# A change to a kernel

A Trainium2 kernel in Tile. Each change is traced through the code before it is run; then its result is given, and at the end why.

## The inputs

From the reference program:

~~~python
D_MODEL = 1024
BATCH = 1
SEQ = 512
DEPTH = 1
DEC_BATCH = 1
DEC_SEQ = 1024
PAST_LEN = 128
N_FOURIER_GROUPS = 4
FOURIER_GROUP_DIM = 128
FOURIER_WIDTH = N_FOURIER_GROUPS * FOURIER_GROUP_DIM
N_RET_HEADS = 8
RET_QK_DIM = 64
RET_V_DIM = 128
RET_QK_WIDTH = N_RET_HEADS * RET_QK_DIM
RET_V_WIDTH = N_RET_HEADS * RET_V_DIM
CHUNK = 128
ROPE_THETA = 10000.0
D_FF = 2816
CONV_WIDTH = 3
NORM_EPS = 1e-6
GN_EPS = 1e-5
IN_SPLITS = [FOURIER_WIDTH, RET_QK_WIDTH, RET_QK_WIDTH, RET_V_WIDTH, RET_V_WIDTH, D_MODEL, D_MODEL]
IN_WIDTH = sum(IN_SPLITS)
kernel_name = "hybrid_fnet_retention_convglu_encoder"
_drawn_inputs = setup_inputs
def setup_inputs(seed: int = 0) -> dict:
    key = jax.random.key(seed)
    ks = jax.random.split(key, 16)
    f32 = jnp.float32
    gamma0 = 1.0 - 2.0 ** (-5.0 - np.arange(N_RET_HEADS, dtype=np.float32))
    logit0 = jnp.asarray(np.log(gamma0 / (1.0 - gamma0)).astype(np.float32))
    decay_logit = logit0[None, None, :] + 0.05 * jax.random.normal(ks[7], (DEPTH, 2, N_RET_HEADS), f32)
    return {
        "x_prompt": jax.random.normal(ks[0], (BATCH, SEQ, D_MODEL), f32),
        "x_sample": jax.random.normal(ks[1], (DEC_BATCH, DEC_SEQ, D_MODEL), f32),
        "norm1_g": 1.0 + 0.02 * jax.random.normal(ks[2], (DEPTH, D_MODEL), f32),
        "w_in": jax.random.normal(ks[3], (DEPTH, D_MODEL, IN_WIDTH), f32) * D_MODEL ** -0.5,
        "w_four_proj": jax.random.normal(ks[4], (DEPTH, FOURIER_WIDTH, D_MODEL), f32) * FOURIER_WIDTH ** -0.5,
        "w_ret_proj": jax.random.normal(ks[5], (DEPTH, RET_V_WIDTH, D_MODEL), f32) * RET_V_WIDTH ** -0.5,
        "w_out": jax.random.normal(ks[6], (DEPTH, D_MODEL, D_MODEL), f32) * D_MODEL ** -0.5,
        "ret_decay_logit": decay_logit,
        "norm2_g": 1.0 + 0.02 * jax.random.normal(ks[8], (DEPTH, D_MODEL), f32),
        "w_up": jax.random.normal(ks[9], (DEPTH, D_MODEL, 2 * D_FF), f32) * D_MODEL ** -0.5,
        "conv_w": jax.random.normal(ks[10], (DEPTH, CONV_WIDTH, D_FF), f32) * CONV_WIDTH ** -0.5,
        "conv_b": 0.01 * jax.random.normal(ks[11], (DEPTH, D_FF), f32),
        "w_down": jax.random.normal(ks[12], (DEPTH, D_FF, D_MODEL), f32) * D_FF ** -0.5,
        "final_norm_g": 1.0 + 0.02 * jax.random.normal(ks[13], (D_MODEL,), f32),
    }
def setup_inputs(seed=0):
    import zlib
    import numpy as np
    out = dict(_drawn_inputs(seed))
    spreads = {}
    factors = {'norm1_g': 3.409, 'norm2_g': 4.077, 'conv_b': 23.395, 'final_norm_g': 7.509}
    for name, (base, spread) in spreads.items():
        noise = np.random.default_rng([zlib.crc32(name.encode()), seed]).standard_normal(out[name].shape)
        drawn = base * np.exp(spread * noise) if base else spread * noise
        out[name] = __import__('jax').numpy.asarray(drawn.astype(out[name].dtype))
    for name, factor in factors.items():
        out[name] = (out[name] * factor).astype(out[name].dtype)
    return out
~~~

## The kernel

This version passes the check below. Parts that the changes do not touch are left out, as marked.

~~~python
from contextlib import ExitStack
import numpy as np
import concourse.bass as bass
from concourse import mybir
F32 = mybir.dt.float32
F32R = mybir.dt.float32r
AF = mybir.ActivationFunctionType
ALU = mybir.AluOpType
PSUM = bass.MemoryType.PSUM
DRAM = bass.MemoryType.DRAM
P = 128
KD = 8
TC = 512
FF = 22
HEADS = 8
EPS = 1e-6
GN_EPS = 1e-5
LOG2E = 1.4426950408889634
SEQS = ((0, 4, 0, 1), (4, 8, 1, 2))
SL_F, SL_GA, SL_GRET, SL_QKV, SL_GB = 0, 4, 12, 20, 36
SL_RP, SL_WO, SL_DL = 44, 52, 60
N_SLABS = 62
DN_GROUPS = ((0, 2), (2, 5), (5, 8), (8, 11))
OPS = ("A11", "S1", "S2", "A12", "S3", "S4", "A22")
C_ID, C_CS, C_POS, C_SEL, C_END = 0, 128, 256, 260, 388
R_A1, R_A2, R_COS, R_SIN, R_END = 0, 128, 256, 512, 1024
V_G1, V_G2, V_GF, V_CW, V_CB, V_DL, V_END = 0, 8, 16, 24, 90, 112, 128
def emit(ctx, tc, x, wsl, wup, wdq, wd0, wfour, tab, cst, rcst, vec, out):
    nc = tc.nc
    const = ctx.enter_context(tc.tile_pool(name="const", bufs=1))
    dram = ctx.enter_context(tc.tile_pool(name="spill", bufs=1, space=DRAM))
    uctx, wctx = ExitStack(), ExitStack()
    upool = uctx.enter_context(tc.tile_pool(name="u", bufs=24))
    psp = ctx.enter_context(tc.tile_pool(name="ps", bufs=8, space=PSUM))
    def bank(cols=512):
        t = psp.tile([P, 512], F32, name="bank", tag="bank")
        return t if cols == 512 else t[:, :cols]
    cs = const.tile([P, C_END], F32, name="cs")
    vc = const.tile([P, V_END], F32, name="vc")
    ones = const.tile([P, 1], F32, name="ones")
    nc.gpsimd.memset(ones, 1.0)
    warm = const.tile([P, 1], F32, name="warm")
    nc.scalar.activation(warm, ones, AF.Identity)
    mhalf = const.tile([P, 8], F32, name="mhalf")
    nc.gpsimd.memset(mhalf, -0.5)
    two = const.tile([P, 1], F32, name="two")
    nc.gpsimd.memset(two, 2.0)
    ident = cs[:, C_ID:C_ID + P]
    nc.sync.dma_start(vc, vec)
    def spill(name):
        return dram.tile([P, TC], F32, name=name, tag=name)
# ... lines 52 to 55 left out
    def utile(kind, dtype=F32R):
        return upool.tile([P, TC], dtype, name=kind, tag=kind)
    def split(h, l, src):
        nc.scalar.copy(h, src)
        nc.vector.tensor_tensor(l, src, h.bitcast(F32), op=ALU.subtract)
    state = {"ww": (1152, 1032)}
    def tmp(name):
        pool, tag, bufs = state["tmp"]
        return pool.tile([P, TC], F32, name=name, tag=tag, bufs=bufs)
    def wtiles():
        wpool = state["w"]
        wide, cols = state["ww"]
        r = wpool.tile([P, wide], F32, name="wr", tag="wr", bufs=2)
        state["turn"] += 1
        pool, n = (state["wx"], 1) if state["wx"] and state["turn"] % 5 == 4 or state["turn"] < 0 else (wpool, 4)
        return (r, *(pool.tile([P, cols], F32R, name=x, tag=x, bufs=n) for x in ("wl", "wh")))
    def slab(src, cols=1024):
        r, l, h = wtiles()
        nc.sync.dma_start(r[:, :cols], src)
        split(h[:, :cols], l[:, :cols], r[:, :cols])
        return h, l
    def slab_piece(src, k, r, hl):
        if r is None:
            r, *lh = wtiles()
            hl = lh[::-1]
        c = slice(k * 256, (k + 1) * 256)
        nc.sync.dma_start(r[:, c], src[:, c])
        split(hl[0][:, c], hl[1][:, c], r[:, c])
        return r, hl
    def wslab(i):
        return slab(wsl[i])
    def mm3(o, lh, ll, rh, rl, first, last, go_on=False):
        nc.tensor.matmul(o, lh, rh, start=first, stop=False, skip_group_check=go_on)
        nc.tensor.matmul(o, ll, rh, start=False, stop=False, skip_group_check=go_on)
        nc.tensor.matmul(o, lh, rl, start=False, stop=last, skip_group_check=go_on)
    def proj_steps(ps, w, act):
        for k in range(KD):
            c = slice(k * P, (k + 1) * P)
            mm3(ps, w[0][:, c], w[1][:, c], act[0][k], act[1][k], k == 0, k == KD - 1)
            if k in (2, 5):
                yield
    def proj(w, act):
        ps = bank()
        for _ in proj_steps(ps, w, act):
            pass
        return ps
    def rstd_cols(acc, n=4):
        ps = bank(n)
        for c in range(n):
            nc.tensor.matmul(ps[:, c:c + 1], acc[:, c * P:(c + 1) * P], ones, start=True, stop=True)
        v = const.tile([P, 4], F32, name="nv", tag="nv", bufs=1)[:, :n]
        r = const.tile([P, 4], F32, name="nr", tag="nr", bufs=9)[:, :n]
        nc.vector.tensor_scalar(v, ps, 1.0 / 1024.0, EPS, op0=ALU.mult, op1=ALU.add)
        nc.gpsimd.tensor_tensor(r, v, mhalf[:, 0:n], op=ALU.pow)
        return r
    def rstd_rows(r, n=4):
        ps = bank()
        for c in range(n):
            nc.tensor.matmul(ps[:, c * P:(c + 1) * P], r[:, c:c + 1].broadcast_to([P, P]), ident,
                             start=True, stop=True)
        return ps
    class SumSq:
        def __init__(self, first=None, pool=False):
            self.acc, self.first, self.pool = None, first, pool
        def add(self, src, pool=False):
            sq = (self.first if self.acc is None and self.first is not None else tmp("sq"))[:, :src.shape[1]]
            if self.pool or pool:
                nc.gpsimd.tensor_tensor(sq, src, src, op=ALU.mult)
            else:
                nc.scalar.activation(sq, src, AF.Square)
            if self.acc is None:
                self.acc = sq
            else:
                (nc.gpsimd if self.pool else nc.vector).tensor_tensor(self.acc, self.acc, sq, op=ALU.add)
    state["w"] = wctx.enter_context(tc.tile_pool(name="w", bufs=4, reuse_waits="tile"))
    bctx = ExitStack()
    rc = bctx.enter_context(tc.tile_pool(name="rc", bufs=1, reuse_waits="tile"))
    state.update(wx=bctx.enter_context(tc.tile_pool(name="wx", bufs=1, reuse_waits="tile")), turn=-1)
    fctx = ExitStack()
    pqp = fctx.enter_context(tc.tile_pool(name="pq", bufs=1, side="right", reuse_waits="tile"))
    f1ctx = ExitStack()
    fp = f1ctx.enter_context(tc.tile_pool(name="f1", bufs=13, side="right", reuse_waits="tile"))
    state["tmp"] = fp, "f2", 13
    u = [None] * 3
    rcol, rrow = [None] * 3, [None] * 3
    class Prep:
        def __init__(self, t):
            self.t = t
            self.ss = SumSq(rc.tile([P, R_END], F32, name="rs", tag="rs")[:, :TC] if t == 0 else None, t == 2)
            self.xs = []
            u[t] = ([], [])
        def fetch(self):
            k = len(self.xs)
            if self.t == 1:
                xs = tmp("xs")
            else:
                xs = pqp.tile([P, 516], F32, name="xs", tag=f"pq1{k // 4}{k // 2 % 2}{'hl'[k % 2]}")[:, :TC]
            nc.sync.dma_start(xs, x[self.t, len(self.xs)])
            self.xs.append(xs)
        def scale(self):
            k = len(u[self.t][0])
            xs = self.xs[k]
            g = vc[:, V_G1 + k:V_G1 + k + 1]
            h, l = utile("uh"), utile("ul")
            nc.scalar.activation(h, xs, AF.Identity, scale=g)
            nc.vector.scalar_tensor_tensor(l, xs, g, h.bitcast(F32), op0=ALU.mult, op1=ALU.subtract)
            u[self.t][0].append(h)
            u[self.t][1].append(l)
        def square(self, k):
            self.ss.add(self.xs[k], self.t == 1 and k % 2 == 1)
            self.xs[k] = None
        def cols(self):
            rcol[self.t] = rstd_cols(self.ss.acc)
        def rows(self):
            ps = rstd_rows(rcol[self.t])
            rrow[self.t] = rc.tile([P, TC], F32, name=f"rrow{self.t}")
            nc.scalar.copy(rrow[self.t], ps)
    def f_slab(pr, kk):
        return wslab(SL_F + 2 * pr + kk)
    def f_mm(ps, g, t, k):
        c = slice((k % 4) * 256 + g % 2 * P, (k % 4) * 256 + (g % 2 + 1) * P)
        w = wf[g // 2][k // 4]
        mm3(ps, w[0][:, c], w[1][:, c], u[t][0][k], u[t][1][k], k == 0, k == KD - 1)
    ft = {}
    def f_evac(t, g, ps):
        ft[t, g] = fp.tile([P, TC], F32, name="ft", tag="f2")
        nc.scalar.copy(ft[t, g], ps)
    def f_proj(t, g):
        ps = bank()
        for k in range(KD):
            f_mm(ps, g, t, k)
        f_evac(t, g, ps)
    pq = {}
    z64 = [[fp.tile([P, n, 4], F32R, name=f"z64{i}{n}", bufs=1) for i in range(2)] for _, n, _, _ in SEQS]
    def channel_dft(si, pr):
        c0, ncs, t0, nt = SEQS[si]
        zt = []
        for c2 in range(ncs // 2):
            ps = bank()
            zh = fp.tile([P, 512], F32R, name="zh", tag="f2")
            zl = fp.tile([P, 512], F32R, name="zl", tag="f2")
            for j in range(2):
                c = 2 * c2 + j
                b = slice(j * 256, (j + 1) * 256)
                o = ps[:, b].rearrange("p (q g j) -> p q g j", q=2, g=2)
                for gi in range(2):
                    src = ft[t0 + c // 4, 2 * pr + gi]
                    nc.tensor.matmul(o[:, :, gi], src[:, (c % 4) * P:(c % 4 + 1) * P],
                                     cs[:, C_CS:C_CS + P], start=True, stop=True)
            for j in range(2):
                c = 2 * c2 + j
                b = slice(j * 256, (j + 1) * 256)
                r = rcol[t0 + c // 4][:, c % 4:c % 4 + 1]
                nc.scalar.activation(zh[:, b], ps[:, b], AF.Identity, scale=r)
                nc.vector.scalar_tensor_tensor(zl[:, b], ps[:, b], r, zh.bitcast(F32)[:, b],
                                               op0=ALU.mult, op1=ALU.subtract)
            for z, zz in ((zh, z64[si][0]), (zl, z64[si][1])):
                nc.vector.tensor_copy(zz[:, 2 * c2:2 * c2 + 2, 2 * pr:2 * pr + 2],
                                      z.bitcast(F32).rearrange("p (c q x) -> p c q x", c=2, q=2)[:, :, 1, 0:128:64])
            zt.append((zh, zl))
        return zt
    def sequence_dft(si, zts):
        c0, ncs, t0, nt = SEQS[si]
        spans = nt
        acc = {pr: [[bank(258) for _ in range(spans)] for _ in range(2)] for pr in zts}
        acc64 = [bank(258) for _ in range(spans)] if 1 in zts else []
        per = 4 // (2 * spans)
        for c in range(ncs):
            if c % per == 0:
                th, tl = slab(tab[si * 2 + c // per], 1032)
            b = (c % 2) * 256
            for pr, zt in zts.items():
                zh, zl = zt[c // 2]
                for q in range(2):
                    for s in range(spans):
                        col = ((c % per) * 2 * spans + q * spans + s) * 258
                        m = slice(b + q * P, b + (q + 1) * P)
                        args = (th[:, col:col + 258], tl[:, col:col + 258], c == 0, c == ncs - 1)
                        mm3(acc[pr][q][s], zh[:, m], zl[:, m], *args)
                        if q == 0 and pr == 1:
                            mm3(acc64[s][0:4], z64[si][0][:, c], z64[si][1][:, c], *args)
            yield
        w = spans * 258
        for pr in zts:
            for q in range(2):
                h, l = (pqp.tile([P, w], F32R, name=f"pq{x}", tag=f"pq{si}{pr}{q}{x}") for x in "hl")
                for s in range(spans):
                    m = slice(s * 258, (s + 1) * 258)
                    split(h[:, m], l[:, m], acc[pr][q][s])
                pq[si, pr, q] = h, l
        if not acc64:
            return
        m64 = fp.tile([P, 516], F32, name="m64", tag="m64", bufs=1)
        n64 = pqp.tile([P, w], F32R, name=f"n64{si}")
        for s in range(spans):
            nc.scalar.copy(m64[0:4, s * 258:(s + 1) * 258], acc64[s][0:4])
        for s in range(spans):
            m = slice(s * 258, (s + 1) * 258)
            ps = bank(258)
            nc.tensor.matmul(ps, cs[0:4, C_SEL:C_SEL + P], m64[0:4, m], start=True, stop=True)
            nc.scalar.copy(n64[:, m], ps)
            nc.vector.tensor_tensor(n64[32:64, m], ps[32:64], n64.bitcast(F32)[32:64, m], op=ALU.subtract)
        pq[si, 64] = n64
    def gate(pool, tag, ps, t, bufs=None):
        sg = pool.tile([P, TC], F32, name="sg", tag=tag, bufs=bufs)
        nc.vector.tensor_tensor(sg, ps, rrow[t], op=ALU.mult)
        nc.scalar.activation(sg, sg, AF.Sigmoid)
        return sg
    def gb_main(ns, pool, tag, bufs=None):
        for n in ns:
            wgb = wslab(SL_GB + n)
            for t in range(3):
                ps = bank()
                for _ in proj_steps(ps, wgb, u[t]):
                    yield
                sg = gate(pool, tag, ps, t, bufs)
                nc.scalar.dma_start(sb_d[n][t], sg)
                yield
    preps = [Prep(t) for t in range(3)]
    wf = [[None] * 2 for _ in range(2)]
    raw = [None] * 2
    for k in range(4):
        preps[0].fetch()
        for pr in range(2):
            raw[pr], wf[pr][0] = slab_piece(wsl[SL_F + 2 * pr], k, raw[pr], wf[pr][0])
        preps[0].scale()
    for kk in range(4):
        preps[0].fetch()
    for pr in range(2):
        wf[pr][1] = f_slab(pr, 1)
    state["turn"] = -N_SLABS
    for k in range(4):
        preps[0].scale()
    for k in range(KD):
        preps[1].fetch()
    nc.sync.dma_start(cs, cst)
    for k in range(KD):
        preps[0].square(k)
    fps = [bank() for _ in range(4)]
    for k in range(KD):
        for g in range(4):
            f_mm(fps[g], g, 0, k)
    preps[0].cols()
    for g in range(4):
        f_evac(0, g, fps[g])
    for k in range(KD):
        preps[1].scale()
        preps[1].square(k)
    def small(name, cols=16):
        return rc.tile([P, cols], F32, name=name)
    dl = vc[:, V_DL:V_DL + 16]
    a = const.tile([P, 16], F32, name="nv", tag="nv", bufs=1)
    e, z, z2, pl = (fp.tile([P, 16], F32, name=n, bufs=1) for n in ("de", "dz", "dz2", "dp"))
    nc.vector.scalar_tensor_tensor(a, dl, -1.0, dl, op0=ALU.mult, op1=ALU.max)
    nc.vector.tensor_scalar(a, a, -LOG2E, None, op0=ALU.mult)
    nc.gpsimd.tensor_tensor(e, two.broadcast_to([P, 16]), a, op=ALU.pow)
    for k in range(KD):
        preps[2].fetch()
    f_proj(1, 0)
    z00 = channel_dft(0, 0)
    f_proj(1, 1)
    z01 = channel_dft(0, 1)
    preps[1].cols()
    for k in range(KD):
        preps[2].scale()
    for i, _ in enumerate(sequence_dft(0, {0: z00, 1: z01})):
        preps[2].square(2 * i)
        preps[2].square(2 * i + 1)
    f_proj(2, 0)
    nc.vector.tensor_scalar(z, e, 2.0, None, op0=ALU.add)
    nc.vector.reciprocal(z2, z)
    nc.vector.tensor_tensor(z, e, z2, op=ALU.mult)
    nc.vector.tensor_tensor(z2, z, z, op=ALU.mult)
    nc.vector.tensor_scalar(pl, z2, 2.0 / 19.0, None, op0=ALU.mult)
    for m in (17, 15, 13, 11, 9, 7, 5, 3):
        nc.vector.scalar_tensor_tensor(pl, pl, 2.0 / m, z2, op0=ALU.add, op1=ALU.mult)
    nc.vector.scalar_tensor_tensor(pl, pl, 2.0, z, op0=ALU.add, op1=ALU.mult)
    nc.vector.tensor_scalar(z, dl, 0.0, None, op0=ALU.min)
    nc.vector.tensor_tensor(z, z, pl, op=ALU.subtract)
    f_proj(2, 1)
    preps[2].cols()
    l2 = const.tile([P, 16], F32, name="nv", tag="nv", bufs=1)
    nc.vector.tensor_scalar(l2, z, LOG2E, None, op0=ALU.mult)
    ex = rc.tile([P, 2, 2, 8], F32, name="ex")
    for which in range(2):
        for d in range(2):
            col = C_POS + 2 * which + d
            nc.vector.tensor_scalar(ex[:, which, d], l2[:, 8 * d:8 * d + 8], cs[:, col:col + 1],
                                    0.0 if which else -3.0, op0=ALU.mult, op1=ALU.add)
    qk_dec = rc.tile([P, 2, 2, 8], F32, name="qk_dec")
    gx = small("gx", 8)
    nc.vector.tensor_scalar(gx[0:64], l2[0:64, 0:8], 128.0, None, op0=ALU.mult)
    nc.vector.tensor_scalar(gx[64:128], l2[64:128, 8:16], 128.0, None, op0=ALU.mult)
    g128 = small("g128", 8)
    nc.gpsimd.tensor_tensor(g128, two.broadcast_to([P, 8]), gx, op=ALU.pow)
    nc.gpsimd.tensor_tensor(qk_dec.rearrange("p a b c -> p (a b c)"), two.broadcast_to([P, 32]),
                            ex.rearrange("p a b c -> p (a b c)"), op=ALU.pow)
    rs = rc.tile([P, R_END], F32, name="rs", tag="rs")
    nc.sync.dma_start(rs, rcst)
    decD, decT = {}, {}
    def decay_d(hp):
        D = rc.tile([P, 2, P], F32, name="D", tag="D", bufs=4)
        for i in range(2):
            h = 2 * hp + i
            nc.vector.tensor_scalar(D[:, i], rs[:, R_A1:R_A1 + P], l2[:, h:h + 1], None, op0=ALU.mult)
            nc.vector.scalar_tensor_tensor(D[:, i], rs[:, R_A2:R_A2 + P], l2[:, 8 + h:9 + h], D[:, i],
                                           op0=ALU.mult, op1=ALU.add)
        D = D.rearrange("p h n -> p (h n)")
        decD[hp] = D
        for q in range(4):
            m = slice(64 * q, 64 * (q + 1))
            nc.gpsimd.tensor_tensor(D[:, m], two.broadcast_to([P, 64]), D[:, m], op=ALU.pow)
    def decay_t(hp):
        TD = rc.tile([P, 2, P], F32, name="TD", tag="TD", bufs=2)
        ps = bank(256)
        for i in range(2):
            h = 2 * hp + i
            nc.vector.tensor_copy(TD[:, i].rearrange("p (d j) -> p d j", d=2),
                                  qk_dec[:, 0, :, h].unsqueeze(2).broadcast_to([P, 2, 64]))
            nc.tensor.transpose(ps[:, i * P:(i + 1) * P], TD[:, i], ident)
        decT[hp] = TD.rearrange("p h n -> p (h n)")
        nc.vector.tensor_copy(decT[hp], ps)
    z10 = channel_dft(1, 0)
    for hp in range(4):
        decay_d(hp)
    todo = [(t, g) for g in (2, 3) for t in (1, 2)]
    for i, _ in enumerate(sequence_dft(1, {0: z10})):
        if i % 2 == 0 and todo:
            f_proj(*todo.pop(0))
    state["turn"] = -1
    for q in preps:
        q.rows()
    z11 = channel_dft(1, 1)
    fill = gb_main(range(1), fp, "f2", 13)
    next(fill)
    for _ in sequence_dft(1, {1: z11}):
        next(fill, None)
    list(fill)
    f1ctx.close()
    f2ctx = ExitStack()
    f2 = f2ctx.enter_context(tc.tile_pool(name="f2", bufs=2, side="right", reuse_waits="tile"))
    for n in range(KD):
        ra, wl, wh = wtiles()
        rb = ra[:, 640:1152]
        nc.sync.dma_start(ra, wfour[n])
        nc.vector.tensor_tensor(ra[:, 0:256], ra[:, 0:256], rb[:, 0:256], op=ALU.add)
        nc.vector.tensor_tensor(ra[:, 256:512], ra[:, 256:512], rb[:, 256:512], op=ALU.subtract)
        split(wh[:, :640], wl[:, :640], ra[:, :640])
        nc.vector.tensor_copy(wh[64:96, 512:640], wl[64:96, 512:640])
        br = f2.tile([P, 3 * TC], F32, name="br", tag="br")
        for si, (c0, ncs, t0, nt) in enumerate(SEQS):
            S = nt * TC
            b = br[:, t0 * TC:t0 * TC + S]
            for s in range(nt):
                m = slice(s * 258, (s + 1) * 258)
                pe, po = bank(258), bank(258)
                for q, ps in ((1, po), (0, pe)):
                    for pr in range(2):
                        c = slice((2 * q + pr) * P, (2 * q + pr + 1) * P)
                        h, l = pq[si, pr, q]
                        mm3(ps, wh[:, c], wl[:, c], h[:, m], l[:, m], pr == 0, q == 1 and pr == 1)
                    if q == 0:
                        nc.tensor.matmul(ps, wh[:, 512:640], pq[si, 64][:, m], start=False, stop=True)
                ob = f2.tile([P, 258], F32, name="ob", tag="ob")
                nc.scalar.copy(ob, po)
                lo = s * 258
                hi = min(lo + 258, S // 2 + 1)
                nc.vector.tensor_tensor(b[:, lo:hi], pe[:, :hi - lo], ob[:, :hi - lo], op=ALU.add)
                rl, rh = max(lo, 1), min(hi, S // 2)
                nc.vector.tensor_tensor(b[:, S - rl:S - rh:-1], pe[:, rl - lo:rh - lo], ob[:, rl - lo:rh - lo],
                                        op=ALU.subtract)
        wga = wslab(SL_GA + n)
        for t in range(3):
            sg = gate(f2, "sga", proj(wga, u[t]), t)
            nc.vector.tensor_tensor(sg, sg, br[:, t * TC:(t + 1) * TC], op=ALU.mult)
            nc.sync.dma_start(ma_d[n][t], sg)
# ... lines 432 to 434 left out
    def drive(main):
        for _ in main:
            for sd in list(sides):
                if next(sd, sides) is sides:
                    sides.remove(sd)
    rctx = ExitStack()
    rp = rctx.enter_context(tc.tile_pool(name="ret", bufs=2, side="right", reuse_waits="tile"))
    qbds = []
    for i in range(2):
        qbd = rp.tile([P, 2, P], F32, name=f"qbd{i}", tag=f"qbd{i}", bufs=1)
        nc.gpsimd.memset(qbd, 0.0)
        qbds.append(qbd)
    turn = [0]
    class Seq:
        def __init__(self, hp, si):
            self.hp, self.si = hp, si
            self.S, self.qd, self.os = {}, {}, {}
            self.st = None
        def s_tile(self, c):
            if c not in self.S:
                self.S[c] = rp.tile([P, 256], F32, name="S", tag="S", bufs=8)
            return self.S[c]
    def ret_chunk(sq, c, ps):
        hp = sq.hp
        c0, ncs, t0, nt = SEQS[sq.si]
        S = sq.S
        pr = rp.tile([P, 512], F32, name="pr", tag="pr")
        nc.scalar.activation(pr, ps, AF.Identity, scale=rcol[t0 + c // 4][:, c % 4:c % 4 + 1])
        v = pr[:, 256:512]
        t1 = rp.tile([P, 4, 2, 32], F32, name="t1", tag="t1")
        t2 = rp.tile([P, 4, 2, 32], F32, name="t2", tag="t2", bufs=1)
        cos = rs[:, R_COS + 32 * c:R_COS + 32 * (c + 1)]
        sin = rs[:, R_SIN + 64 * c:R_SIN + 64 * (c + 1)].rearrange("p (s j) -> p s j", s=2)
        nc.vector.tensor_tensor(t1.rearrange("p a s j -> p (a s) j"),
                                pr[:, 0:256].rearrange("p (a j) -> p a j", j=32),
                                cos.unsqueeze(1).broadcast_to([P, 8, 32]), op=ALU.mult)
        nc.vector.tensor_tensor(t2, pr[:, 0:256].rearrange("p (a s j) -> p a s j", s=2, j=32)[:, :, ::-1, :],
                                sin.unsqueeze(1).broadcast_to([P, 4, 2, 32]), op=ALU.mult)
        r = rp.tile([P, 384], F32, name="r", tag="r")
        t1f, t2f = (q.rearrange("p a s j -> p a (s j)") for q in (t1, t2))
        nc.vector.tensor_tensor(r[:, 0:256].rearrange("p (h d j) -> p h d j", h=2, d=2),
                                t1f[:, 0:2].unsqueeze(2).broadcast_to([P, 2, 2, 64]),
                                t2f[:, 0:2].unsqueeze(2).broadcast_to([P, 2, 2, 64]), op=ALU.add)
        rk = r[:, 256:384].rearrange("p (h j) -> p h j", h=2)
        nc.vector.tensor_tensor(rk, t1f[:, 2:4], t2f[:, 2:4], op=ALU.add)
        kd = rp.tile([P, 2, 2, 64], F32, name="kd", tag="kd")
        nc.gpsimd.tensor_tensor(kd, rk.unsqueeze(2).broadcast_to([P, 2, 2, 64]),
                                qk_dec[:, 1, :, 2 * hp:2 * hp + 2].rearrange("p d h -> p h d")
                                .unsqueeze(3).broadcast_to([P, 2, 2, 64]), op=ALU.mult)
        yield
        yield
        tp = bank(384)
        for i in (2, 0, 1):
            nc.tensor.transpose(tp[:, i * P:(i + 1) * P], r[:, i * P:(i + 1) * P], ident)
        kT = rp.tile([P, P], F32, name="kT", tag="kT")
        nc.scalar.copy(kT, tp[:, 256:384])
        qbd = qbds[turn[0] % 2]
        turn[0] += 1
        nc.scalar.copy(qbd[0:64, 0], tp[0:64, 0:P])
        nc.vector.tensor_copy(qbd[64:128, 1], tp[64:128, P:2 * P])
        qd = sq.qd[c] = rp.tile([P, 256], F32, name="qd", tag="qd", bufs=9)
        nc.vector.tensor_tensor(qd, tp[:, 0:256], decT[hp], op=ALU.mult)
        yield
        sp = bank(256)
        nc.tensor.matmul(sp, kT, qbd.rearrange("p h n -> p (h n)"), start=True, stop=True)
        sT = rp.tile([P, 256], F32, name="sT", tag="sT")
        nc.vector.scalar_tensor_tensor(sT, sp, 0.125, decD[hp], op0=ALU.mult, op1=ALU.mult)
        yield
        kvp = bank()
        for i in range(2):
            m = slice(i * P, (i + 1) * P)
            nc.tensor.matmul(kvp[:, 256 + i * P:256 + (i + 1) * P], kd[:, i].rearrange("p d j -> p (d j)"),
                             v[:, m], start=True, stop=True)
        for i in range(2):
            m = slice(i * P, (i + 1) * P)
            nc.tensor.matmul(kvp[:, m], sT[:, m], v[:, m], start=True, stop=True)
        if c == 0:
            nc.gpsimd.memset(sq.s_tile(0)[0:64], 0.0)
        if c + 1 < ncs:
            nxt = sq.s_tile(c + 1)
            if c == 0:
                nc.scalar.copy(nxt[0:64], kvp[0:64, 256:512])
            else:
                for i in range(2):
                    m = slice(i * P, (i + 1) * P)
                    nc.vector.scalar_tensor_tensor(nxt[0:64, m], S[c][0:64, m],
                                                   g128[0:64, 2 * hp + i:2 * hp + i + 1],
                                                   kvp[0:64, 256 + i * P:256 + (i + 1) * P],
                                                   op0=ALU.mult, op1=ALU.add)
        else:
            nc.gpsimd.memset(S[c][64:128], 0.0)
        if c > 0:
            nc.scalar.copy(S[c - 1][64:128], kvp[64:128, 256:512])
        sq.os[c] = rp.tile([P, 256], F32, name="o", tag="o", bufs=12)
        nc.scalar.copy(sq.os[c], kvp[:, 0:256])
        if c == ncs - 1:
            sides.append(ret_states(sq))
    def ret_states(sq):
        hp = sq.hp
        c0, ncs, t0, nt = SEQS[sq.si]
        S, qd, os = sq.S, sq.qd, sq.os
        for c in range(ncs - 2, 0, -1):
            for i in range(2):
                m = slice(i * P, (i + 1) * P)
                nc.vector.scalar_tensor_tensor(S[c - 1][64:128, m], S[c][64:128, m],
                                               g128[64:128, 2 * hp + i:2 * hp + i + 1],
                                               S[c - 1][64:128, m], op0=ALU.mult, op1=ALU.add)
        yield
        for q in range(nt):
            st = rp.tile([P, 4, 2, 6], F32, name="st", tag="st")
            mv = rp.tile([P, 4, 2, 2], F32, name="mv", tag="mv")
            rr = rp.tile([P, 8], F32, name="rr", tag="rr")
# ... lines 547 to 567 left out
            yield
    def ret_store(sq, q, i, sg):
        t = SEQS[sq.si][2] + q
        ps = bank()
        for j in range(4):
            nc.tensor.transpose(ps[:, j * P:(j + 1) * P], sq.os[4 * q + j][:, i * P:(i + 1) * P], ident)
        nc.vector.tensor_tensor(sg, ps, sg, op=ALU.mult)
        nc.sync.dma_start(og_d[2 * sq.hp + i][t], sg)
    def ret_stores(todo):
        for args in todo:
            ret_store(*args)
            yield
    def ret_main():
        for hp in range(4):
# ... lines 582 to 601 left out
            for t in range(3):
                for i in range(2):
# ... lines 604 to 606 left out
                    g = rp.tile([P, TC], F32, name="g", tag="g")
                    sg = rp.tile([P, TC], F32, name="sg", tag="sg", bufs=4)
# ... lines 609 to 626 left out
    cp = cctx.enter_context(tc.tile_pool(name="mrg", bufs=5, side="right", reuse_waits="tile"))
    def og_split(t):
        gh, gl = [], []
        for k in range(KD):
            o = cp.tile([P, TC], F32, name="og", tag="st")
            l = cp.tile([P, TC], F32R, name="gl", tag="gl", bufs=KD)
            h = cp.tile([P, TC], F32R, name="gh", tag="gh", bufs=KD)
            nc.sync.dma_start(o, og_d[k][t])
            split(h, l, o)
            gh.append(h)
            gl.append(l)
        return gh, gl
# ... lines 639 to 645 left out
    def left(name, bufs=1, stack=ctx):
        return stack.enter_context(tc.tile_pool(name=name, bufs=bufs, reuse_waits="tile"))
    def right(name, bufs, stack):
        return stack.enter_context(tc.tile_pool(name=name, bufs=bufs, side="right", reuse_waits="tile"))
    state["wx"] = None
    rrp = left("rr")
    rr = [rrp.tile([P, TC], F32, name=f"rr{t}") for t in range(3)]
# ... lines 653 to 661 left out
    def optile(home):
        return home.tile([P, TC], F32R, name="op", tag="op")
    def op_split(i, src):
        l, h = optile(homes[i]), optile(homes[i])
        split(h, l, src)
        return h, l
    def norm2(t, ss):
        r = rstd_cols(ss.acc)
        yield
        ps = rstd_rows(r)
        nc.scalar.copy(rr[t], ps)
    uop = {name: [None] * 4 for name in OPS}
    def u_ops(k):
        a = {}
        for row, t in ((1, 1), (2, 2)):
            for c in range(2):
                kk = k + 4 * c
                v = xp.tile([P, TC], F32, name="xs", tag="xs")
# ... lines 680 to 697 left out
    def chain(*gens):
        for g in gens:
            yield from g
            yield
    def w_ops(src, w):
        raw = wp.tile([P, 2048], F32, name="wr", tag="wr", bufs=2)[:, :4 * w]
        nc.sync.dma_start(raw, src)
        b = raw.rearrange("p (b c) -> p b c", b=4)
        def hl(src, n):
            tag, bufs = ("w", 4) if n == 2 else ("w4", 1)
            l = wp.tile([P, n * 512], F32R, name=tag + "l", tag=tag + "l", bufs=bufs)[:, :n * w]
            h = wp.tile([P, n * 512], F32R, name=tag + "h", tag=tag + "h", bufs=bufs)[:, :n * w]
            split(h, l, src)
            return [(h[:, i * w:(i + 1) * w], l[:, i * w:(i + 1) * w]) for i in range(n)]
        b11, b21 = hl(raw[:, :2 * w], 2)
        ta = wp.tile([P, 1024], F32, name="wt", tag="wt", bufs=2)[:, :2 * w]
        nc.vector.tensor_tensor(ta.rearrange("p (b c) -> p b c", b=2), b[:, 2:4], b[:, 0:3:2], op=ALU.subtract)
        t1, t3 = hl(ta, 2)
        tb = wp.tile([P, 1024], F32, name="wt", tag="wt", bufs=2)[:, :2 * w]
# ... lines 717 to 720 left out
        return {"A11": b11, "A12": b21, "S4": b22, "A22": t4, "S1": t1, "S2": t2, "S3": t3}
    def product(ps, w, act, name, start=False):
        n = len(act[name])
        for k, (h, l) in enumerate(act[name]):
            c = slice(k * P, (k + 1) * P)
            wh, wl = w[name]
            mm3(ps, wh[:, c], wl[:, c], h, l, start and k == 0, k == n - 1, not start)
# ... lines 728 to 748 left out
    def tick():
        for it in list(late):
            if next(it, late) is late:
                late.remove(it)
    def quads(jobs):
        prev = None
        for prep, act, cols, sink, after in jobs:
# ... lines 756 to 770 left out
    for it, t in enumerate(order):
        mh, ml = [], []
        for n in range(KD):
            w = wslab(SL_RP + n)
            ps = proj(w, og)
            l = mp.tile([P, TC], F32R, name="ml", tag="ml")
            h = mp.tile([P, TC], F32R, name="mh", tag="mh")
            sb = cp.tile([P, TC], F32, name="sb", tag="st")
            ma = cp.tile([P, TC], F32, name="ma", tag="st")
# ... lines 780 to 796 left out
        ss = SumSq(rr[0] if t == 0 else None)
        for n in range(KD):
            w = wslab(SL_WO + n)
            ps = proj(w, (mh, ml))
            xr = xp.tile([P, TC], F32, name="xs", tag="xs")
# ... lines 802 to 809 left out
    for _ in pend or ():
# ... lines 811 to 813 left out
    for _ in u_ops(3):
        pass
    nctx.close()
    def dspill(name, cols):
        return dram.tile([P, cols], F32, name=name, tag=name)
    opd = []
    for p in range(FF // 2):
        first, second, s12, s34 = dspill(f"da{p}", TC), *(dspill(f"d{x}{p}", 2 * TC) for x in "bcd")
        opd.append({"A11": first, "A12": second[:, :TC], "A22": second[:, TC:], "S1": s12[:, :TC],
                    "S2": s12[:, TC:], "S3": s34[:, :TC], "S4": s34[:, TC:], "tiles": (first, second, s12, s34)})
    def conv_gelu(dp, j, g, n):
        cw = [vc[:, V_CW + 3 * j + i:V_CW + 3 * j + i + 1] for i in range(3)]
        hc = dp.tile([P, n], F32, name="hc", tag="hc")
        nc.scalar.activation(hc, g, AF.Identity, bias=vc[:, V_CB + j:V_CB + j + 1], scale=cw[1])
        nc.vector.scalar_tensor_tensor(hc[:, 1:], g[:, :n - 1], cw[0], hc[:, 1:], op0=ALU.mult, op1=ALU.add)
        nc.vector.scalar_tensor_tensor(hc[:, :n - 1], g[:, 1:], cw[2], hc[:, :n - 1], op0=ALU.mult, op1=ALU.add)
        nc.scalar.activation(hc, hc, AF.Gelu)
        return hc
    def up_job(dp, j, act, half, after):
        g = dp.tile([P, 2 * half], F32, name="g", tag="g", bufs=2)
        v = dp.tile([P, 2 * half], F32, name="v", tag="v")
        lo, hi = slice(0, half), slice(half, 2 * half)
# ... lines 836 to 849 left out
        def done():
            hc = conv_gelu(dp, j, g, 2 * half)
            nc.vector.tensor_tensor(hc, v, hc, op=ALU.mult)
            after(j, hc)
# ... lines 854 to 857 left out
    H = TC // 2
    LO, HI = slice(0, H), slice(H, TC)
    OPS0 = ("one", "s12h", "s12l", "x1h", "x1l", "s34h", "s34l")
    op0_d = [{name: dram.tile([P, TC], F32, name=f"o{name}{k}", tag=f"o{name}{k}") for name in OPS0}
             for k in range(4)]
    def op0_split(k, name, src):
        h, l = (xp0.tile([P, TC], F32R, name="hl", tag="hl", bufs=2) for _ in range(2))
        split(h, l, src)
        nc.sync.dma_start(op0_d[k][name + "h"], h.bitcast(F32))
        nc.sync.dma_start(op0_d[k][name + "l"], l.bitcast(F32))
    def ops0(k):
        xk = []
        for kk in (k, k + 4):
            v = xp0.tile([P, TC], F32, name="xk", tag="xk")
# ... lines 872 to 876 left out
        one = xp0.tile([P, TC], F32R, name="hl", tag="hl", bufs=2)
# ... lines 878 to 882 left out
        s = xp0.tile([P, TC], F32, name="xk", tag="xk")
# ... lines 884 to 894 left out
    def y_load(t, n):
        if (t, n) in early:
            tag = early[t, n]
            ys[t, n] = xp0.tile([P, TC], F32, name="y", tag=tag, bufs=3 if tag == "xk" else 2)
        elif (t, n) not in ys:
            ys[t, n] = yp.tile([P, TC], F32, name="y", tag="y", bufs=9)
        nc.sync.dma_start(ys[t, n], x2_d[n][t])
    held = []
    def spill_pair(j, a):
# ... lines 904 to 908 left out
        d = opd[j // 2]["tiles"]
        lo, hi = slice(0, TC), slice(TC, 2 * TC)
        nc.sync.dma_start(d[0], a0[:, lo])
        nc.sync.dma_start(d[1], a1)
        s12 = tp.tile([P, 2 * TC], F32, name="v", tag="v")
# ... lines 914 to 916 left out
        s34 = tp.tile([P, 2 * TC], F32, name="v", tag="v")
# ... lines 918 to 920 left out
    for j, _ in enumerate(quads([up_job(tp, j, uop, TC, spill_pair) for j in range(FF)])):
# ... lines 922 to 928 left out
    def final(home, t, m, ss, fast):
        pool, tag, bufs = home
        cols = m.stop - m.start
        for _ in range(2):
            yield
        r = rstd_cols(ss.acc, cols // P)
        for _ in range(2):
            yield
        ps = rstd_rows(r, cols // P)
        rw = pool.tile([P, TC], F32, name="fr", tag=tag, bufs=bufs)[:, :cols]
        nc.scalar.copy(rw, ps[:, :cols])
        for n in range(KD):
# ... lines 941 to 946 left out
            if not fast:
                yield
    def y_done(t, n, m, ss):
        y = ys[t, n][:, m]
        ss.add(y)
        nc.scalar.activation(y, y, AF.Identity, scale=vc[:, V_GF + n:V_GF + n + 1])
        if t:
            nc.sync.dma_start(x2_d[n][t], y)
    def final_rows(t, ss):
        for _ in range(2):
            yield
        r = rstd_cols(ss.acc)
        for _ in range(2):
            yield
        nc.scalar.copy(rr[t], rstd_rows(r))
    def final_late(t, n):
        y = opa.tile([P, TC], F32, name="fy", tag="op")
        nc.sync.dma_start(y, x2_d[n][t])
        nc.vector.tensor_tensor(y, y, rr[t], op=ALU.mult)
        nc.sync.dma_start(out[t, n], y)
    def down_job(gi, q, act, sums):
        p0, p1 = DN_GROUPS[gi]
        def sink(what, ps):
# ... lines 970 to 986 left out
    def act_ops(p):
        ops = {}
        for name in OPS:
            l, h = (optile(home) for home in pair_homes[p])
            nc.sync.dma_start(l.bitcast(F32), opd[p][name])
            nc.scalar.copy(h, l.bitcast(F32))
            nc.vector.tensor_tensor(l, l.bitcast(F32), h.bitcast(F32), op=ALU.subtract)
            ops[name] = h, l
        return ops
    uop0 = {name: [None] * 4 for name in OPS}
    def u_ops0():
        def get(k, name):
            o = optile(opa)
            nc.sync.dma_start(o.bitcast(F32), op0_d[k][name])
            return o
# ... lines 1002 to 1009 left out
    def down_jobs():
        sums = None
        for gi, (p0, p1) in enumerate(DN_GROUPS):
            pairs = [act_ops(p) for p in range(p0, p1)]
            act = {name: [o[name] for o in pairs] for name in OPS}
            if gi == len(DN_GROUPS) - 1:
                sums = {t: SumSq(yp.tile([P, TC], F32, name=f"acc{t}")) for t in (1, 2)}
# ... lines 1017 to 1024 left out
    for _ in quads(down_jobs()):
# ... lines 1026 to 1034 left out
    def keep(j, a):
        pool, tag, bufs = ap[0 if j < 11 else 1 if j < 20 else 2]
        l, h = (pool.tile([P, TC], F32R, name=x, tag=tag, bufs=bufs) for x in ("al", "ah"))
        split(h, l, a)
        acts[j] = h, l
    for j, _ in enumerate(quads([up_job(t0p, j, uop0, H, keep) for j in range(FF)])):
# ... lines 1041 to 1045 left out
    for n in range(KD):
        ys[0, n] = opa.tile([P, TC], F32, name="y", tag="op")
        nc.sync.dma_start(ys[0, n], x2_d[n][0])
    for n in range(KD):
        ps = bank()
# ... lines 1051 to 1060 left out
        ss = SumSq()
# ... lines 1062 to 1077 left out
    xs = np.concatenate([np.asarray(inputs["x_prompt"])[0], np.asarray(inputs["x_sample"])[0]], axis=0)
    x = f(xs.reshape(3, TC, KD, P).transpose(0, 2, 3, 1))
    def cols(w, n):
        return w[:, n * P:(n + 1) * P].reshape(KD, P, P).transpose(1, 0, 2).reshape(P, 1024)
# ... lines 1082 to 1088 left out
    for pr in range(2):
# ... lines 1090 to 1105 left out
    for gi, (p0, p1) in enumerate(DN_GROUPS):
        rows = w_dn[2 * P * p0:2 * P * p1].reshape(p1 - p0, 2, P, 2, 4, P)
# ... lines 1108 to 1113 left out
    rows = np.zeros((P, 1152 // P, 1024), np.float32)
    for pr in range(2):
        for gi in range(2):
# ... lines 1117 to 1127 left out
    tab = []
    for S, spans in ((512, 1), (1024, 2)):
# ... lines 1130 to 1133 left out
        per = 2 // spans
        both = both.reshape(S // (P * per), per, P, spans * 516).transpose(0, 2, 1, 3)
        tab.append(both.reshape(-1, P, 1032))
    tab = f(np.concatenate(tab))
# ... lines 1138 to 1165 left out
def kernel(**inputs):
# ... lines 1167 to 1171 left out
    args = [nc.dram_tensor(n, a.shape, F32, kind="ExternalInput").ap() for n, a in arrays]
    out = nc.dram_tensor("out", (3, KD, P, TC), F32, kind="ExternalOutput").ap()
# ... lines 1174 to 1179 left out
~~~

## The check

Each version is built for the chip and then run in the instruction-level simulator with its race detector on. The run must end, and the outputs must be finite and agree with the reference within bounds. A version can fail by a data race, a semaphore race, a deadlock, NaN or inf, wrong values, a read of memory that it has not written, or a refusal by the build. The simulator fills memory that was never written with NaN and refuses most reads of bytes that still belong to an earlier tile. Tile gives a tile its slot at its first write; tiles of one tag take their slots in the order in which the code first writes them, while other ready work may be reordered; a deadlock over slots is found when the kernel is built.

## Change 1, to the kernel above

~~~diff
--- before.py
+++ after.py
@@ -69,10 +69,10 @@
         state["turn"] += 1
         pool, n = (state["wx"], 1) if state["wx"] and state["turn"] % 5 == 4 or state["turn"] < 0 else (wpool, 4)
         return (r, *(pool.tile([P, cols], F32R, name=x, tag=x, bufs=n) for x in ("wl", "wh")))
-    def slab(src, cols=1024):
+    def slab(src, cols=1024, rows=P):
         r, l, h = wtiles()
-        nc.sync.dma_start(r[:, :cols], src)
-        split(h[:, :cols], l[:, :cols], r[:, :cols])
+        nc.sync.dma_start(r[:rows, :cols], src)
+        split(h[:rows, :cols], l[:rows, :cols], r[:rows, :cols])
         return h, l
     def slab_piece(src, k, r, hl):
         if r is None:
@@ -117,8 +117,11 @@
     class SumSq:
         def __init__(self, first=None, pool=False):
             self.acc, self.first, self.pool = None, first, pool
-        def add(self, src, pool=False):
-            sq = (self.first if self.acc is None and self.first is not None else tmp("sq"))[:, :src.shape[1]]
+        def add(self, src, pool=False, inplace=False):
+            if inplace:
+                sq = src
+            else:
+                sq = (self.first if self.acc is None and self.first is not None else tmp("sq"))[:, :src.shape[1]]
             if self.pool or pool:
                 nc.gpsimd.tensor_tensor(sq, src, src, op=ALU.mult)
             else:
@@ -162,7 +165,7 @@
             u[self.t][0].append(h)
             u[self.t][1].append(l)
         def square(self, k):
-            self.ss.add(self.xs[k], self.t == 1 and k % 2 == 1)
+            self.ss.add(self.xs[k], self.t == 1 and k % 2 == 1, self.t > 0)
             self.xs[k] = None
         def cols(self):
             rcol[self.t] = rstd_cols(self.ss.acc)
@@ -177,42 +180,58 @@
         w = wf[g // 2][k // 4]
         mm3(ps, w[0][:, c], w[1][:, c], u[t][0][k], u[t][1][k], k == 0, k == KD - 1)
     ft = {}
+    fx = [[fp.tile([P, 1], F32, name=f"fx{si}{g}", bufs=1) for g in range(4)] for si in range(2)]
     def f_evac(t, g, ps):
-        ft[t, g] = fp.tile([P, TC], F32, name="ft", tag="f2")
-        nc.scalar.copy(ft[t, g], ps)
+        f = ft[t, g] = fp.tile([P, TC], F32, name="ft", tag="f2")
+        r = rrow[t]
+        lo = (TC // 2, TC, 0)[t]
+        if lo:
+            nc.vector.tensor_tensor(f[:, :lo], ps[:, :lo], r[:, :lo], op=ALU.mult)
+        if lo < TC:
+            nc.vector.tensor_tensor(f[:, lo + 1:], ps[:, TC - 1:lo:-1], r[:, TC - 1:lo:-1], op=ALU.mult)
+            nc.vector.tensor_tensor(fx[min(t, 1)][g], ps[:, lo:lo + 1], r[:, lo:lo + 1], op=ALU.mult)
+            nc.gpsimd.memset(f[:, lo:lo + 1], 0.0)
     def f_proj(t, g):
         ps = bank()
         for k in range(KD):
             f_mm(ps, g, t, k)
         f_evac(t, g, ps)
+    cr = fp.tile([P, P], F32, name="cr", bufs=1)
     pq = {}
-    z64 = [[fp.tile([P, n, 4], F32R, name=f"z64{i}{n}", bufs=1) for i in range(2)] for _, n, _, _ in SEQS]
+    z64 = [[fp.tile([P, n // 2 + 1, 4], F32R, name=f"z64{i}{n}", bufs=1) for i in range(2)] for _, n, _, _ in SEQS]
     def channel_dft(si, pr):
         c0, ncs, t0, nt = SEQS[si]
+        half = ncs // 2
         zt = []
-        for c2 in range(ncs // 2):
+        for c2 in range(half // 2):
             ps = bank()
             zh = fp.tile([P, 512], F32R, name="zh", tag="f2")
             zl = fp.tile([P, 512], F32R, name="zl", tag="f2")
             for j in range(2):
                 c = 2 * c2 + j
-                b = slice(j * 256, (j + 1) * 256)
-                o = ps[:, b].rearrange("p (q g j) -> p q g j", q=2, g=2)
+                o = ps[:, j * 256:(j + 1) * 256].rearrange("p (q g j) -> p q g j", q=2, g=2)
                 for gi in range(2):
-                    src = ft[t0 + c // 4, 2 * pr + gi]
-                    nc.tensor.matmul(o[:, :, gi], src[:, (c % 4) * P:(c % 4 + 1) * P],
-                                     cs[:, C_CS:C_CS + P], start=True, stop=True)
-            for j in range(2):
-                c = 2 * c2 + j
-                b = slice(j * 256, (j + 1) * 256)
-                r = rcol[t0 + c // 4][:, c % 4:c % 4 + 1]
-                nc.scalar.activation(zh[:, b], ps[:, b], AF.Identity, scale=r)
-                nc.vector.scalar_tensor_tensor(zl[:, b], ps[:, b], r, zh.bitcast(F32)[:, b],
-                                               op0=ALU.mult, op1=ALU.subtract)
+                    g = 2 * pr + gi
+                    up = ft[t0 + nt - 1, g][:, (nt == 1) * 256:]
+                    m = slice(c * P, (c + 1) * P)
+                    nc.tensor.matmul(o[:, :, gi], ft[t0, g][:, m], cs[:, C_CS:C_CS + P], start=True, stop=False)
+                    nc.tensor.matmul(o[:, :, gi], up[:, m], cr, start=False, stop=True)
+            split(zh, zl, ps)
             for z, zz in ((zh, z64[si][0]), (zl, z64[si][1])):
                 nc.vector.tensor_copy(zz[:, 2 * c2:2 * c2 + 2, 2 * pr:2 * pr + 2],
                                       z.bitcast(F32).rearrange("p (c q x) -> p c q x", c=2, q=2)[:, :, 1, 0:128:64])
             zt.append((zh, zl))
+        ps = bank(256)
+        zx = fp.tile([P, TC], F32R, name="zx", tag="f2")
+        zh, zl = zx[0:1, 0:256], zx[0:1, 256:512]
+        o = ps[0:1].rearrange("p (q g j) -> p q g j", q=2, g=2)
+        for gi in range(2):
+            nc.tensor.matmul(o[:, :, gi], fx[si][2 * pr + gi], cs[:, C_CS:C_CS + P], start=True, stop=True)
+        split(zh, zl, ps[0:1])
+        for z, zz in ((zh, z64[si][0]), (zl, z64[si][1])):
+            nc.vector.tensor_copy(zz[0:1, half, 2 * pr:2 * pr + 2],
+                                  z.bitcast(F32).rearrange("p (q x) -> p q x", q=2)[:, 1, 0:128:64])
+        zt.append((zh, zl))
         return zt
     def sequence_dft(si, zts):
         c0, ncs, t0, nt = SEQS[si]
@@ -220,7 +239,9 @@
         acc = {pr: [[bank(258) for _ in range(spans)] for _ in range(2)] for pr in zts}
         acc64 = [bank(258) for _ in range(spans)] if 1 in zts else []
         per = 4 // (2 * spans)
-        for c in range(ncs):
+        half = ncs // 2
+        mid = slab(tab[si * 2 + half // per, 0:1, 0:spans * 258], spans * 258, 1)
+        for c in range(half):
             if c % per == 0:
                 th, tl = slab(tab[si * 2 + c // per], 1032)
             b = (c % 2) * 256
@@ -230,10 +251,17 @@
                     for s in range(spans):
                         col = ((c % per) * 2 * spans + q * spans + s) * 258
                         m = slice(b + q * P, b + (q + 1) * P)
-                        args = (th[:, col:col + 258], tl[:, col:col + 258], c == 0, c == ncs - 1)
+                        args = (th[:, col:col + 258], tl[:, col:col + 258], c == 0, c == half - 1)
                         mm3(acc[pr][q][s], zh[:, m], zl[:, m], *args)
                         if q == 0 and pr == 1:
                             mm3(acc64[s][0:4], z64[si][0][:, c], z64[si][1][:, c], *args)
+            for pr, zt in zts.items() if c == 0 else ():
+                zh, zl = zt[-1]
+                for s in range(spans):
+                    args = *(m[0:1, s * 258:(s + 1) * 258] for m in mid), False, False
+                    mm3(acc[pr][0][s], zh[:, 0:P], zl[:, 0:P], *args)
+                    if pr == 1:
+                        mm3(acc64[s][0:4], z64[si][0][0:1, half], z64[si][1][0:1, half], *args)
             yield
         w = spans * 258
         for pr in zts:
@@ -289,6 +317,8 @@
     for k in range(KD):
         preps[1].fetch()
     nc.sync.dma_start(cs, cst)
+    nc.gpsimd.tensor_copy(cr[:, :65], cs[:, C_CS:C_CS + 65])
+    nc.gpsimd.tensor_scalar(cr[:, 65:], cs[:, C_CS + 65:C_CS + P], -1.0, None, op0=ALU.mult)
     for k in range(KD):
         preps[0].square(k)
     fps = [bank() for _ in range(4)]
@@ -296,11 +326,14 @@
         for g in range(4):
             f_mm(fps[g], g, 0, k)
     preps[0].cols()
+    preps[0].rows()
     for g in range(4):
         f_evac(0, g, fps[g])
     for k in range(KD):
         preps[1].scale()
         preps[1].square(k)
+    preps[1].cols()
+    preps[1].rows()
     def small(name, cols=16):
         return rc.tile([P, cols], F32, name=name)
     dl = vc[:, V_DL:V_DL + 16]
@@ -315,12 +348,13 @@
     z00 = channel_dft(0, 0)
     f_proj(1, 1)
     z01 = channel_dft(0, 1)
-    preps[1].cols()
     for k in range(KD):
         preps[2].scale()
-    for i, _ in enumerate(sequence_dft(0, {0: z00, 1: z01})):
-        preps[2].square(2 * i)
-        preps[2].square(2 * i + 1)
+        preps[2].square(k)
+    preps[2].cols()
+    preps[2].rows()
+    for _ in sequence_dft(0, {0: z00, 1: z01}):
+        pass
     f_proj(2, 0)
     nc.vector.tensor_scalar(z, e, 2.0, None, op0=ALU.add)
     nc.vector.reciprocal(z2, z)
@@ -333,7 +367,6 @@
     nc.vector.tensor_scalar(z, dl, 0.0, None, op0=ALU.min)
     nc.vector.tensor_tensor(z, z, pl, op=ALU.subtract)
     f_proj(2, 1)
-    preps[2].cols()
     l2 = const.tile([P, 16], F32, name="nv", tag="nv", bufs=1)
     nc.vector.tensor_scalar(l2, z, LOG2E, None, op0=ALU.mult)
     ex = rc.tile([P, 2, 2, 8], F32, name="ex")
@@ -380,11 +413,8 @@
         decay_d(hp)
     todo = [(t, g) for g in (2, 3) for t in (1, 2)]
     for i, _ in enumerate(sequence_dft(1, {0: z10})):
-        if i % 2 == 0 and todo:
-            f_proj(*todo.pop(0))
+        f_proj(*todo.pop(0))
     state["turn"] = -1
-    for q in preps:
-        q.rows()
     z11 = channel_dft(1, 1)
     fill = gb_main(range(1), fp, "f2", 13)
     next(fill)
~~~

### Trace

**Step 1. The hunks in order.**
- `slab` gains `rows=P`; the DMA and `split` touch only `[:rows, :cols]` of the `wr`, `wh`, `wl` tiles.
- `SumSq.add` gains `inplace`; `square` passes `self.t > 0`, so for t = 1, 2 the squares overwrite the `xs` tiles.
- New `fx` tiles (8 of `[P, 1]`, `f1` pool). `f_evac` scales by `rrow[t]` and stores some halves reversed.
- New `cr` `[P, 128]`; `z64` shrinks to `n // 2 + 1` rows.
- `channel_dft` runs half the chunks, folds with a second matmul on `cr`, and appends a one-row pair cut from `zx`, tag `f2`.
- `sequence_dft` calls `slab` once more for `mid`, halves the chunk loop, and adds one-row products at `c == 0`.
- `cr` is filled on GpSimd. `cols()`/`rows()` move earlier, the interleaved squares move, and the `f_proj` todo runs on every trip.

**Step 2. Reversal in `f_evac`.** For t = 0, `lo` = 256: `f[:, :256]` is direct. `f[:, 257:]` has 255 columns, and `ps[:, 511:256:-1]` covers 511 down to 257, also 255. Column 256 is memset to 0, and `fx[0][g]` takes position 256. For t = 1, `lo` = 512, so everything is direct and the second branch is skipped. For t = 2, `lo` = 0: the first branch is skipped, `f[:, 1:]` has 511 columns and `511:0:-1` has 511; `fx[1]` takes sequence position 512. Each vector instruction has one PSUM input (`ps`) and one SBUF input (`r`), and the memset targets SBUF. Every column of each `f` is written.

**Step 3. The folding arithmetic.** Chunk c adds positions s and S − s. `up` for sequence 0 is `ft[0, g][:, 256:]`, width 256, with c = 0, 1 giving slices 0:128 and 128:256. For sequence 1 it is `ft[2, g]`, with c = 0..3. `cr` keeps columns 0 to 64 and negates 65 to 127. Columns 0:64 go to q = 0 (cosine, even). Column 64 is the q = 1, j = 0 column that `z64` picks out through `[:, :, 1, 0:128:64]`, so it is treated as even as well; the table's construction is left out, but this use agrees with that reading. The sines are odd, hence negated.

Do the accumulation groups in one bank clash? For each gi the order is start, accumulate, then the next start. Each group is finished before the next start clears the bank's bits, and matmuls on the PE run in program order.

**Step 4. The middle row.** `fx` is `[P, 1]`, so M = 1 and the output is `ps[0:1]`, 128 columns per gi. `split` fills both halves of `zx[0:1, 0:512]`. `zz[0:1, half, ...]` uses row 2 of 3 for sequence 0 and row 4 of 5 for sequence 1. The table row: with spans = 1, per = 2, `half // per` = 1, so `tab[1]`, row 0, is position 256; with spans = 2, per = 1, `tab[6]`, row 0, is position 512. Columns 0 to `spans * 258` are the q = 0 columns. Shapes and indices agree.

**Step 5. Moved statistics and in-place squares.** `preps[0].rows()` now precedes `f_evac(0, ...)`, so `rrow[0]` has a writer. `preps[1].rows()` precedes `f_proj(1, 0)`, and `preps[2].rows()` precedes `f_proj(2, 0)`. `scale()` for a tile comes before its in-place square: for t = 1 in the same loop, for t = 2 in the new loop. `acc` becomes `xs[0]`, and later squares are their own tiles. The `nv` tag has one buffer: `preps[2].cols()` now takes it after `a`, and `a`'s readers end at `e`; `l2` follows. `cr` reads `cs` after the DMA into `cs`. Nothing here fails.

**Step 6. PSUM banks and `f2` slots.** At the first evacuation there are four `fps` banks, one from `rstd_cols` and one from `rstd_rows`: six of eight. `sequence_dft(0)` holds 4 + 1 banks. The widest `f2` moment is four old `ft`, five tiles from `z10` (two zh/zl pairs and `zx`), and four `ft` from the todo list: 13 of 13. The todo list has four entries and the loop now yields four times, so no pop from an empty list.

**Step 7. Where does `mid` live?** Does an extra long-lived slab fit its tag? `wtiles` reads:
`pool, n = (state["wx"], 1) if state["wx"] and state["turn"] % 5 == 4 or state["turn"] < 0 else (wpool, 4)`.
Start-up calls raise `turn` from −1 to 0, 1 (two raw pieces), then 2, 3 (two `f_slab` calls): four pairs in `wpool`, filling its four slots. They are `wf`, read by `f_mm` until the last `f_proj`.
Then `state["turn"] = -N_SLABS`, that is −62. No other `wtiles` call comes before `sequence_dft(0, ...)`.

**Step 8. First trip of `sequence_dft(0)` by hand.** `mid = slab(tab[1, 0:1, 0:258], 258, 1)`: turn becomes −61, which is below 0, so `wl` and `wh` come from `wx` with `bufs=1`. The first write by `split` takes the only `wh` and `wl` slots of `wx`.
At c = 0, `c % per == 0`, so `th, tl = slab(tab[0], 1032)`: turn −60, still below 0, again `wx`, `bufs=1`, same tags. The first write of `th` must wait until `mid` is released, and `mid` is released only after its last reader.
The readers of `mid` are the new `mm3(acc[pr][0][s], zh[:, 0:P], zl[:, 0:P], *args)` and the `acc64` one, written after the c = 0 products and with first = False.

**Step 9. Can `mid`'s readers run before `th` is written?** They write `acc[pr][0][s]`, the bank that the c = 0 products open with `start` = `c == 0`. Both write the same 258 columns of the same tile, so the mid product depends on the c = 0 product before it. That product reads `th[:, col:col + 258]`. The chain is: `th` write → release of `mid` → mid product → c = 0 product → `th` write. It is a closed cycle.
Is there another slot? `wx` is opened with `bufs=1`, and the `tile` call passes `bufs=n` with n = 1. `wr` has two buffers, so raw staging is not the obstacle. Writing only row 0 of `mid` does not help, since a slot is a whole tile.
Before the change each slab in this phase was dead before the next one was written, so one slot served. `mid` is the first one held across another.

**Step 10. The same place in sequence 1.** `sequence_dft(1, {0: z10})` runs with turn still far below 0 and repeats the cycle. The last call comes after `turn = -1`: its `mid` gets turn 0 and the normal pool. That does not rescue the earlier ones.

**Step 11. Remaining places.** Space grows by eight small `fx` tiles and the 512-byte `cr`, with smaller `z64`; the total cannot be formed from the lines shown. The K = 1 products start at partition 0, legal for lhsT and rhs alike. Left-out lines (`ret_chunk`, `quads`, `_layout` and others) do not bear on the cycle.

**Step 12. Weighing.** The arithmetic, the shapes and the moved statistics hold. The one fault is the slot cycle on `wh`/`wl` of `wx`, which no schedule avoids because data dependence through `acc` and `th` closes it. The forecast is that the build finds a deadlock over slots at the first `sequence_dft`.

Verdict before the run: it deadlocks (chance of passing: 4 in 100).

### Result

The version deadlocked.

~~~text
DeadlockException: Deadlock detected!
Tile wh_732 (needed by I-734, InstTensorCopy from kernel.py::59) is waiting for a slot of tag 'wh' (without tag= or offset=, a tile's tag is its name) of pool 'wx' (bufs=1); all of that tag's slots are held by wh_726.
Tile wr_972 (needed by I-975, InstDMACopy from kernel.py::74) is waiting for a slot of tag 'wr' (without tag= or offset=, a tile's tag is its name) of pool 'w' (bufs=2); all of that tag's slots are held by wr_730, wr_966.
Tile TD_4813 (needed by I-4815, InstTensorCopy from kernel.py::406) is waiting for a slot of tag 'TD' (without tag= or offset=, a tile's tag is its name) of pool 'rc' (bufs=2); all of that tag's slots are held by TD_2766, TD_3669.
If the tiles on a line above must be live at the same time, raise bufs= for their tag or give some of them another tag.
  line 1204, in kernel: with _tile.TileContext(nc) as tc, ExitStack() as ctx:
~~~

## Trying a fix

Steps 8 and 9 found this fault. Line one is their cycle: `wh_732` is the first `th` half, awaiting the only `wh` slot of `wx`, held by `wh_726`, the half of `mid`. The `wr` and `TD` lines (`wr_972`, `TD_4813`) likely only follow. The repair must end `mid` before `th` is written.

~~~diff
--- before.py
+++ after.py
@@ -242,4 +242,11 @@
         half = ncs // 2
         mid = slab(tab[si * 2 + half // per, 0:1, 0:spans * 258], spans * 258, 1)
+        for pr, zt in zts.items():
+            zh, zl = zt[-1]
+            for s in range(spans):
+                args = *(m[0:1, s * 258:(s + 1) * 258] for m in mid), True, False
+                mm3(acc[pr][0][s], zh[:, 0:P], zl[:, 0:P], *args)
+                if pr == 1:
+                    mm3(acc64[s][0:4], z64[si][0][0:1, half], z64[si][1][0:1, half], *args)
         for c in range(half):
             if c % per == 0:
@@ -252,15 +259,8 @@
                         col = ((c % per) * 2 * spans + q * spans + s) * 258
                         m = slice(b + q * P, b + (q + 1) * P)
-                        args = (th[:, col:col + 258], tl[:, col:col + 258], c == 0, c == half - 1)
+                        args = (th[:, col:col + 258], tl[:, col:col + 258], c == 0 and q == 1, c == half - 1)
                         mm3(acc[pr][q][s], zh[:, m], zl[:, m], *args)
                         if q == 0 and pr == 1:
                             mm3(acc64[s][0:4], z64[si][0][:, c], z64[si][1][:, c], *args)
-            for pr, zt in zts.items() if c == 0 else ():
-                zh, zl = zt[-1]
-                for s in range(spans):
-                    args = *(m[0:1, s * 258:(s + 1) * 258] for m in mid), False, False
-                    mm3(acc[pr][0][s], zh[:, 0:P], zl[:, 0:P], *args)
-                    if pr == 1:
-                        mm3(acc64[s][0:4], z64[si][0][0:1, half], z64[si][1][0:1, half], *args)
             yield
         w = spans * 258
~~~

The middle products now open the q = 0 and `acc64` banks and finish with `mid` before `th` is requested, in both sequences. The q = 1 banks still open at c = 0, and every stop stays on the last trip. No tile or byte is added. The remaining risks are a wrong start flag, which the recount excludes, and a second fault hidden by the deadlock, such as the exactly full 13 `f2` slots or the left-out table layout. Passing is likely. Chance of passing: 82 in 100.

The patched version passed the check.

The run confirms that the deadlock is gone and that the kernel passes the check with the middle products first; it was not run on a chip. The patch cures the fault and keeps the folding. It gives up only the order in which c = 0 opened the q = 0 and `acc64` sums.

"must end `mid`" is too strong: a slot of its own would also break the cycle; whether it fits was not tried. "exactly full 13 `f2` slots" repeats step 6, where 9 are needed.

## Why change 1 failed

The rule, from the message and `wtiles`: when all slots of a tag are held, at least one of the tiles in them must have no use left that depends on the tile waiting for a slot. Here the tag has one slot, so `mid` itself had to meet this. Before the change, the readers of each slab drawn from `wx` in this phase did not depend on the next slab, so one slot served. The patched version restores that: the products of `mid` open the sums and need no `th`.

On a chip. The build stops while the instructions are being ordered, so no program exists and nothing reaches a chip.

The trace in hindsight. Steps 7 to 9 decided it and hold.

Step 6 is false: "13 of 13". The four old `ft` are last read in `channel_dft(1, 0)`, before the todo tiles are needed, so that moment needs 5 + 4 = 9. Earlier, eight `xs` of t = 1 and four `ft` of t = 0 make 12.

Step 10 is false: "its `mid` gets turn 0". `next(fill)` runs first and its `wslab` takes turn 0, so `mid` gets turn 1. The pool is still `w`.

Steps 3 and 4 rested on the left-out table. The patched version keeps the folding, `cr` and the table row of step 4, and its pass supports both steps in the simulator. Step 11's space doubt did not show: the patched version adds no tile and was built. Step 11 also counts `ret_chunk` among the left-out lines, but that function is printed in full.

To carry over. When a change holds one slab across the next call of a helper that hands out rotating tiles, work out from its counter which pool and how many slots each call gets. If the held tiles fill all slots of the tag, check that at least one of them can be released without the tile that waits; with one slot, that is the held slab itself.
